# A change to a kernel

A Trainium2 kernel in raw Bass. Each change is traced through the code before it is run; then its result is given, and at the end why.

## The inputs

From the reference program:

~~~python
D_MODEL = 1024
BATCH = 1
SEQ = 512
DEPTH = 2
HEAD_DIM = 64
N_A_LAYERS = DEPTH // 2
N_B_LAYERS = DEPTH - N_A_LAYERS
MEM_LEN = 256
MEM_HEADS = 4
MEM_W = MEM_HEADS * HEAD_DIM
CONV_W = D_MODEL - MEM_W
CONV_K = 31
NSA_HEADS = (D_MODEL - MEM_W) // HEAD_DIM
NSA_W = NSA_HEADS * HEAD_DIM
NSA_KV_GROUPS = 2
HEADS_PER_GROUP = NSA_HEADS // NSA_KV_GROUPS
CMP_L = 32
CMP_STRIDE = 16
CMP_HID = 256
SEL_L = 64
N_SEL = 16
WIN = 512
Q_BLOCK = 128
D_FF = 4 * D_MODEL
KV_W = 6 * NSA_KV_GROUPS * HEAD_DIM
A_IN_W = 2 * CONV_W + MEM_W
B_IN_W = NSA_W + MEM_W + 3 * NSA_HEADS
DEPTH_2 = 1
RWKV_HEADS = 8
RWKV_WIDTH = RWKV_HEADS * HEAD_DIM
ATT_Q_HEADS = 8
ATT_KV_HEADS = 2
ATT_GROUP = ATT_Q_HEADS // ATT_KV_HEADS
ATT_WIDTH = ATT_Q_HEADS * HEAD_DIM
KV_WIDTH = ATT_KV_HEADS * HEAD_DIM
WINDOW = 128
BLOCK = 128
DECAY_LORA = 32
ICLR_LORA = 32
GATE_LORA = 96
D_FF_2 = 2816
N_BRANCH = 2
RMS_EPS = 1e-6
GN_EPS = 64e-5
ATT_COLS = ATT_WIDTH + 2 * KV_WIDTH
DEPTH_3 = 1
CHUNK = 64
def setup_inputs(seed=0):
    out = dict(first_inputs(seed))
    for name, value in second_inputs(seed + 1).items():
        if name != "x":
            out[name + "_2"] = value
    for name, value in third_inputs(seed + 2).items():
        if name != "x":
            out[name + "_3"] = value
    return out
def setup_inputs(seed=0):
    import zlib
    import numpy as np
    out = dict(_drawn_inputs(seed))
    spreads = {}
    factors = {'b_gate_b': 8.0, 'cmp_pe_k': 3.62, 'b_ada_3': 4.495, 'ssm_d_3': 5.839, 'b_glu_3': 6.192}
    for name, (base, spread) in spreads.items():
        noise = np.random.default_rng([zlib.crc32(name.encode()), seed]).standard_normal(out[name].shape)
        drawn = base * np.exp(spread * noise) if base else spread * noise
        out[name] = __import__('jax').numpy.asarray(drawn.astype(out[name].dtype))
    for name, factor in factors.items():
        out[name] = (out[name] * factor).astype(out[name].dtype)
    return out
~~~

## The kernel

This version passes the check below. Parts that the changes do not touch are left out, as marked.

~~~python
from contextlib import ExitStack
from typing import Callable, NamedTuple
import numpy as np
import concourse.bass as bass
from concourse import mybir
F = mybir.dt.float32
R = mybir.dt.float32r
I32 = mybir.dt.int32
ALU = mybir.AluOpType
ACT = mybir.ActivationFunctionType
AX = mybir.AxisListType
MUL, ADD, SUB, MAX, MIN = ALU.mult, ALU.add, ALU.subtract, ALU.max, ALU.min
class Clock:
# ... lines 14 to 17 left out
    def up(self, *name):
        self.n += self.by
        if name:
            self.mark(*name)
        return self.sem, self.by
# ... lines 23 to 26 left out
    def at(self, *name):
        return self.sem, (self.of.get(name, 0) if Clock.draft else self.of[name])
# ... lines 29 to 32 left out
class Ring:
    def __init__(self, tiles, former=None, at=0):
        self.former, self.at = former, at
        self.tiles, self.keys, self.n, self.given, self.slot = tiles, [], 0, {}, {}
    def take(self, *key):
# ... lines 38 to 43 left out
        free = (None, 0) if i < m else self.given.get(self.keys[i - m], (None, 0))
# ... lines 45 to 48 left out
    def last(self, m):
        return [self.given.get(key, (None, 0)) for key in self.keys[self.n - m:self.n]]
    def room(self, *key):
        i, m = (0 if Clock.draft else self.keys.index(key)), len(self.tiles)
        return self.given.get(self.keys[i - m], (None, 0)) if i >= m else (None, 0)
    def last_of(self, tile):
        i = self.n - 1 - (self.n - 1 - tile) % len(self.tiles)
        return self.given.get(self.keys[i], (None, 0))
    def of(self, *key):
        return self.slot.get(key, self.tiles[0]) if Clock.draft else self.slot[key]
    def give(self, clock, *key):
        up = clock.up(*key)
# ... lines 61 to 67 left out
    def then_inc(self, sem, by):
        return self
IDLE = Idle()
class Seq:
    def __init__(self, eng):
        self.eng, self.met = eng, {}
    def wait_ge(self, sem, v):
        if v > self.met.get(id(sem), 0):
            self.met[id(sem)] = v
            if self.eng is not None:
                self.eng.wait_ge(sem, v)
# ... lines 79 to 91 left out
    def f(self, out, src, func, bias=None, scale=1.0, accum=None):
        if self.eng is None:
            return IDLE
        kw = {} if accum is None else {"accum_out": accum}
        if bias is not None:
            kw["bias"] = bias
        return self.eng.activation(out, src, func, scale=scale, **kw)
# ... lines 99 to 101 left out
    def ts(self, out, a, s1, op0, s2=None, op1=None):
        if self.eng is None:
            return IDLE
        if op1 is None:
            return self.eng.tensor_scalar(out, a, s1, None, op0)
        return self.eng.tensor_scalar(out, a, s1, s2, op0, op1)
# ... lines 108 to 140 left out
class Net:
    NRAW, NSPL, PIECES = 3, 3, 12
    def __init__(self, nc, ctx, A, out):
# ... lines 144 to 146 left out
        self.P, self.C, self.D, self.G = Clock(sem("pe")), Clock(sem("act")), Clock(sem("dve")), Clock(sem("pool"))
# ... lines 148 to 153 left out
        self.raw = [sb(f"raw{i}", [128, 2048]) for i in range(self.NRAW)]
        self.lent_base = -(-nc.sbuf_base // 32) * 32
        self.whi = [sb(f"whi{i}", [128, 2048], R) for i in range(self.NSPL)]
# ... lines 157 to 172 left out
        self.raw_in = [Clock(sem(f"raw_in{i}"), 16) for i in range(self.NRAW)]
# ... lines 174 to 180 left out
        self.clocks = [self.P, self.C, self.D, self.G, *self.raw_in, *self.x_in, *self.small_in.values(),
# ... lines 182 to 186 left out
        self.split_at, self.pair_at, self.out_at, self.pair_first, self.out_first = {}, {}, {}, {}, {}
# ... lines 188 to 210 left out
    def restart(self):
        for x in (*self.clocks, *self.rings):
            x.restart()
        self.n_load = self.n_split = self.n_piece = self.n_pair = self.n_outs = self.ada_n = self.ada_d = 0
    def load(self, kind, src, kt, nw, after, gain=None):
# ... lines 216 to 219 left out
        return i, self.raw[i % self.NRAW][:, 0:kt * nw].rearrange("p (k n) -> p k n", k=kt)
    def slab(self, W, r0, kt, c0, nw, after=None, gain=None):
# ... lines 222 to 226 left out
        hi, lo = (t[q // 4 % self.NSPL][:, 0:kt * nw].rearrange("p (k n) -> p k n", k=kt) for t in (self.whi, self.wlo))
# ... lines 228 to 232 left out
    def pieces(self, n, align=1):
        while self.n_piece % align:
            self.piece_free[self.n_piece] = self.free_piece(self.n_piece)
# ... lines 236 to 238 left out
    def free_piece(self, q):
        return self.piece_free.get(q - self.PIECES, (None, 0))
    def piece(self, tiles, q):
        t = tiles[q // 4 % self.NSPL][:, 512 * (q % 4):512 * (q % 4) + 512]
        return t.rearrange("p (k n) -> p k n", k=4)
    BLOCKS = "A11", "A12", "S1", "S2", "A22", "S4", "S3"
    OPENS, CLOSES = (0, 1, 2, 4), (1, 4, 5, 6)
    def block_of(self, s, name):
        w = self.raw[self.pair_at[s][0] % self.NRAW][:, :].rearrange("p (k n) -> p k n", k=8)
        at = dict(A11=w[:, 0:4, 0:128], A12=w[:, 4:8, 0:128], A21=w[:, 0:4, 128:256], A22=w[:, 4:8, 128:256])
        four = lambda t: t[:, :].rearrange("p (k n) -> p k n", k=4)
        at.update(S3=at["A21"], S1=four(self.sums_t[0]), S2=four(self.sums_t[1]), S4=four(self.sums_t[2]))
        return at[name]
    def token_block(self, n, k):
        if n in (3, 4, 6):
            i = (3, 4, 6).index(n)
            return self.tok_t["hi"][i][:, k, :], self.tok_t["lo"][i][:, k, :]
        row, c = {0: (k, 0), 1: (4 + k, 0), 2: (k, 256), 5: (4 + k, 256)}[n]
        return self.ah[:, row, c:c + 256], self.al[:, row, c:c + 256]
    def pair_pe(self, e, key, W, c0, after=None, first=False):
        P, C, D = self.P, self.C, self.D
        src = W[0:1024, c0:c0 + 256].rearrange("(k p) n -> p k n", p=128)
        i, _ = self.load("pairs", src, 8, 256, after)
        s, self.n_pair = self.n_pair, self.n_pair + 1
        q = self.pieces(7)
        self.pair_at[s] = i, q
        banks = []
        for n in range(3):
            bank, free = self.ps.take(key, n)
            e.wait_ge(*free)
            banks.append(bank)
        a, c, b, m = banks[0][:, 0:256], banks[0][:, 256:512], banks[1][:, 0:256], banks[2][:, 0:256]
        for n, out in enumerate((b, a, c, b, m, c, b)):
            e.wait_ge(*D.at("low", s, n))
            if first and n in (2, 3, 4, 6):
                e.wait_ge(*D.at(key[0], "tokens", n))
            if n == 3:
                e.wait_ge(*C.at(key, "P1"))
            elif n == 5:
                e.wait_ge(*C.at(key, "P5"))
            elif n == 6:
                e.wait_ge(*C.at(key, "U2"))
            hi, lo = self.piece(self.whi, q + n), self.piece(self.wlo, q + n)
            for k in range(4):
                xh, xl = self.token_block(n, k)
                e.mm(out, hi[:, k, :], xh, k == 0 and n in self.OPENS, False)
                e.mm(out, hi[:, k, :], xl, False, False)
                t = e.mm(out, lo[:, k, :], xh, False, k == 3 and n in self.CLOSES)
            t.then_inc(*P.up(key, "product", n))
            self.piece_free[q + n] = P.now()
    def pair_sums_pool(self, g, s):
        G, D, b = self.G, self.D, lambda name: self.block_of(s, name)
        used = lambda name: D.at("low", s - 1, self.BLOCKS.index(name)) if s else (None, 0)
        g.wait_ge(*used("S1"))
        g.tt(b("S1"), b("A22"), b("A21"), ADD).then_inc(*G.up("sum", s, "S1"))
        g.wait_ge(*G.now())
        g.tt(b("S3"), b("A11"), b("A21"), SUB).then_inc(*G.up("sum", s, "S3"))
        g.wait_ge(*used("S2"))
        g.tt(b("S2"), b("S1"), b("A11"), SUB).then_inc(*G.up("sum", s, "S2"))
        g.wait_ge(*used("S4"))
        g.wait_ge(*G.now())
        g.tt(b("S4"), b("A12"), b("S2"), SUB).then_inc(*G.up("sum", s, "S4"))
    def outs_pe(self, e, name, g, down, kt, n0, T):
        P, u = self.P, g % 2
        src = down[512 * g:512 * g + 128 * kt, 128 * n0:128 * n0 + 256].rearrange("(k p) n -> p k n", p=128)
        i, _ = self.load("outs", src, kt, 256, None)
        o, self.n_outs = self.n_outs, self.n_outs + 1
        q = self.pieces(2)
        self.out_at[o] = i, q
        for j in range(2):
            bank, free = self.ps.take((name, "down", g), n0 + j)
            e.wait_ge(*free)
            e.wait_ge(*self.G.at("out low", o, j))
            hi, lo = self.piece(self.whi, q + j), self.piece(self.wlo, q + j)
            for k in range(kt):
                if n0 + j == 0:
                    e.wait_ge(*self.D.at(name, "h", g, k))
                xh, xl = T["hh"][:, u, k, :], T["hl"][:, u, k, :]
                e.mm(bank[:, :], hi[:, k, :], xh, k == 0, False)
                e.mm(bank[:, :], hi[:, k, :], xl, False, False)
                t = e.mm(bank[:, :], lo[:, k, :], xh, False, k == kt - 1)
            t.then_inc(*P.up((name, "down", g), n0 + j))
            self.piece_free[q + j] = P.now()
    def outs_split_pool(self, g, o):
# ... lines 323 to 335 stand in the diff
            a.wait_ge(*self.free_piece(q + n))
            a.wait_ge(*(self.raw_in[i % self.NRAW].at(i) if name[0] == "A" else self.G.at("sum", s, name)))
            a.f(self.piece(self.whi, q + n), self.block_of(s, name), ACT.Copy).then_inc(*self.C.up("high", s, n))
            yield
    def pair_low_dve(self, d, s):
        i, q = self.pair_at.get(s, (0, 0))
        for n, name in enumerate(self.BLOCKS):
            d.wait_ge(*self.C.at("high", s, n))
            d.tt(self.piece(self.wlo, q + n), self.block_of(s, name), self.piece(self.whi, q + n).bitcast(F),
                 SUB).then_inc(*self.D.up("low", s, n))
            self.raw_free[i] = self.D.now()
            yield
    def pair_parts_act(self, a, key, m1, m2, free1, free2):
        P, C = self.P, self.C
        X, Y, Z = (self.ps.of(key, n) for n in range(3))
        a.wait_ge(*P.at(key, "product", 0))
        a.wait_ge(*free1)
        a.f(m1[:, 0:256], Y[:, 0:256], ACT.Copy).then_inc(*C.up(key, "P1"))
        yield
        a.wait_ge(*P.at(key, "product", 2))
        a.wait_ge(*free2)
        a.f(m2[:, 256:512], X[:, 256:512], ACT.Copy).then_inc(*C.up(key, "P5"))
        yield
        a.wait_ge(*P.at(key, "product", 3))
        a.f(m1[:, 256:512], Y[:, 0:256], ACT.Copy).then_inc(*C.up(key, "U2"))
        yield
        a.wait_ge(*P.at(key, "product", 4))
        a.f(m2[:, 0:256], Z[:, 0:256], ACT.Copy).then_inc(*self.ps.give(C, key, 2))
        C.mark(key, "P4")
        yield
    def pair_first_dve(self, d, key, m1):
        d.wait_ge(*self.C.at(key, "U2"))
        d.wait_ge(*self.P.at(key, "product", 5))
        d.tt(m1[:, :], m1[:, :], self.ps.of(key, 0)[:, :], ADD).then_inc(*self.ps.give(self.D, key, 0))
    def pair_second_dve(self, d, key, m2):
        d.wait_ge(*self.C.at(key, "P4"))
        d.wait_ge(*self.P.at(key, "product", 6))
        m = m2[:, :].rearrange("p (h t) -> p h t", h=2)
        u = self.ps.of(key, 1)[:, 0:256].unsqueeze(1).to_broadcast([128, 2, 256])
        d.tt(m, m, u, ADD).then_inc(*self.ps.give(self.D, key, 1))
    def token_values(self):
        v, w = self.tok_t["v"]
        return v[:, :, 0:256], v[:, :, 256:512], w[:, :, 0:256], w[:, :, 256:512]
    def token_value_act(self, a, name, k, src, shift):
        a.f(self.tok_t["v"][k // 4][:, k % 4, :], src, ACT.Identity, bias=shift).then_inc(*self.C.up(name, "token value", k))
    def token_sums_dve(self, d, name):
        D, (v11, v12, v21, v22) = self.D, self.token_values()
        d.wait_ge(*self.C.at(name, "token value", 7))
        d.tt(v11, v12, v11, SUB).then_inc(*D.up(name, "sum of tokens", 2))
        d.tt(v12, v22, v12, SUB).then_inc(*D.up(name, "sum of tokens", 6))
        d.wait_ge(*D.now())
        d.tt(v22, v22, v11, SUB).then_inc(*D.up(name, "sum of tokens", 3))
        d.wait_ge(*D.now())
        d.tt(v21, v21, v22, SUB).then_inc(*D.up(name, "sum of tokens", 4))
    def token_parts(self, n):
        v11, v12, v21, v22 = self.token_values()
        src = {2: v11, 3: v22, 4: v21, 6: v12}[n]
        if n == 2:
            return src, self.ah[:, 0:4, 256:512], self.al[:, 0:4, 256:512]
        i = (3, 4, 6).index(n)
        return src, self.tok_t["hi"][i][:, :, :], self.tok_t["lo"][i][:, :, :]
    def tokens_high_act(self, a, name, n):
        src, hi, _ = self.token_parts(n)
        a.wait_ge(*self.D.at(name, "sum of tokens", n))
        a.f(hi, src, ACT.Copy).then_inc(*self.C.up(name, "tokens", n))
    def tokens_low_dve(self, d, name, n):
        src, hi, lo = self.token_parts(n)
        d.wait_ge(*self.C.at(name, "tokens", n))
        d.tt(lo, src, hi.bitcast(F), SUB).then_inc(*self.D.up(name, "tokens", n))
    def barrier(self, e, own, name, banks=False):
        own.mark("end", name)
        for other in (self.P, self.C, self.D):
            if other is not own and (banks or own is not self.P):
                e.wait_ge(*other.at("end", name))
    def ended(self, name):
        return lambda: [x.at("end", name) for x in (self.P, self.C, self.D)]
    def sync(self, s):
        for i, (kind, src, kt, nw, after, gain) in enumerate(self.loads):
            slot = i % self.NRAW
            if i >= self.NRAW:
                s.wait_ge(*self.raw_free.get(i - self.NRAW, (None, 0)))
# ... lines 417 to 419 left out
            dst = self.raw[slot][:, 0:kt * nw].rearrange("p (k n) -> p k n", k=kt)
            if i in self.u_before:
                self.load_u(s, self.u_before[i])
            s.dma(dst, src).then_inc(*self.raw_in[slot].up(i))
# ... lines 424 to 427 left out
    def gpsimd(self, g):
        G, j, pair, outs, stick = self.G, 0, 0, 0, True
        for i, (kind, src, kt, nw, after, gain) in enumerate(self.loads):
# ... lines 431 to 433 left out
            if kind not in ("split", "pairs", "outs"):
                continue
            m, slot = kt * nw, i % self.NRAW
            for w in after() if after else ():
                g.wait_ge(*w)
            g.wait_ge(*self.raw_in[slot].at(i))
# ... lines 440 to 443 left out
            if kind == "outs":
                self.outs_split_pool(g, outs)
                self.raw_free[i] = G.now()
                outs += 1
                continue
            q = self.split_at[j]
            raw, hi, lo = self.raw[slot], self.whi[q // 4 % self.NSPL], self.wlo[q // 4 % self.NSPL]
            for p in range(q, q + 4):
                g.wait_ge(*self.free_piece(p))
            if gain:
                for k in range(0, kt, 4):
                    w = raw[:, nw * k:nw * k + 4 * nw].rearrange("p (k n) -> p k n", k=4)
                    g.tt(w, w, gain(k).unsqueeze(2).to_broadcast([128, 4, nw]), MUL).then_inc(*G.up())
                g.wait_ge(*G.now())
            for c in range(0, m, 1024):
                s = slice(c, min(c + 1024, m))
                g.ts(hi[:, s], raw[:, s], 1.0, MUL, 0.0, ADD).then_inc(*G.up())
            g.wait_ge(*G.now())
            for c in range(0, m, 512):
                s = slice(c, min(c + 512, m))
                g.tt(lo[:, s], raw[:, s], hi[:, s].bitcast(F), SUB).then_inc(*G.up())
# ... lines 465 to 505 left out
    def lin_opening(self, e, parts, act, high, low, order=range(8), unread=0):
# ... lines 507 to 515 left out
        for k in order:
            ah, al = act(k)
            e.wait_ge(*high(k))
# ... lines 519 to 587 left out
    def root_act(self, a, name, n, d, eps, after, ring=None):
# ... lines 589 to 612 left out
    def running_sum_pe(self, e, name, after, ring=None):
# ... lines 614 to 617 left out
    def roots_pe(self, e, name, after, by_token, ring=None):
# ... lines 619 to 708 left out
        C = self.C
# ... lines 710 to 808 left out
    def attention_pe(self, e, name, units, T, ready, streams={}, blocks=0, lag=0, rings=None):
        P, (sr, tr) = self.P, rings or (self.ps, self.ps)
        for s in range(len(units) // 2 + 3 + lag):
# ... lines 812 to 817 left out
            if s == 0:
                self.stream(e, banks[0], streams.get(0, 0))
# ... lines 820 to 826 left out
            if 0 <= i < len(units) and units[i].get("tail") and units[i]["o"][6]:
# ... lines 828 to 839 left out
            for i in (2 * s - 4, 2 * s - 3):
                if 0 <= i < len(units):
# ... lines 842 to 844 left out
                    if i % 2 == 0:
                        self.stream(e, bank, streams.get(s, 0))
# ... lines 847 to 857 left out
            for j in range(len(pair[0][1]["v"]) if pair else 0):
                for i, u in pair:
# ... lines 860 to 864 left out
                    if end:
                        t.then_inc(*P.up(name, "v", i))
                        if ends and not u.get("tail"):
# ... lines 868 to 870 left out
    def attention_act(self, a, name, units, T, out, blocks=0, lag=0, rings=None):
        C, (sr, tr) = self.C, rings or (self.ps, self.ps)
        for s in range(len(units) // 2 + 3 + lag):
            pair = [i for i in (2 * s - 2, 2 * s - 1) if 0 <= i < len(units)]
            for i in pair:
# ... lines 876 to 882 left out
                if units[i].get("sink") is not None:
# ... lines 884 to 902 left out
    def attention_dve(self, d, name, units, T, out=None, between=None, blocks=0, lag=0, rings=None):
        D, (sr, tr) = self.D, rings or (self.ps, self.ps)
        for s in range(len(units) // 2 + 3 + lag):
            if between:
                between()
            for i in (2 * s, 2 * s + 1):
                if i < len(units):
# ... lines 910 to 914 left out
                    d.red(nm, sr.of(name, "s", i)[:, 0:u["nk"]], MAX, negate=True).then_inc(
                        *(D.up(name, "max", i) if u.get("sink") is None else D.up()))
                    if u.get("sink") is not None:
# ... lines 918 to 928 left out
            if 0 <= i < len(units):
# ... lines 930 to 932 left out
                if u.get("sink") is not None:
# ... lines 934 to 936 left out
                if u.get("guard"):
# ... lines 938 to 1045 left out
        P, C, D = self.P, self.C, self.D
# ... lines 1047 to 1133 left out
        P, C, D = self.P, self.C, self.D
# ... lines 1135 to 1187 left out
        P, C, D = self.P, self.C, self.D
# ... lines 1189 to 1290 left out
        P, C, D = self.P, self.C, self.D
# ... lines 1292 to 1368 left out
            k = next(centred, -1)
            if k >= 0:
                self.centre_dve(d, "cvmean", self.cv, self.cv, [k])
        self.attention_dve(d, "mem0", self.mem_units(0, self.aqm, 0, 0), self.mem_at, out, between)
        self.root_dve(d, "cvvar", 512)
        d.wait_ge(*D.now())
        for k in range(6):
            d.wait_ge(*C.at("cvvar", "sq", k))
            d.tt(self.cv[:, k, :], self.cv[:, k, :], self.rb[:, :], MUL).then_inc(*D.up("cvvar", "normed", k))
        D.mark("out0", "rb free")
        for j in range(6):
            d.wait_ge(*C.at("silu", j))
            d.tt(self.al[:, j, :], self.sq.of("silu", j)[:, :], self.ah[:, j, :].bitcast(F), SUB).then_inc(
                *self.sq.give(D, "silu", j))
        self.residual_dve(d, "out0", lambda n: 1.0, self.after_conf)
        self.barrier(d, D, "conf")
    def centre_dve(self, d, name, dst, src, tiles):
        for k in tiles:
            d.wait_ge(*self.P.at(name, "sum"))
            d.wait_ge(*self.C.at(name, "sum"))
            d.tt(dst[:, k, :], src[:, k, :], self.rb[:, :], ADD).then_inc(*self.D.up(name, "centred", k))
    def residual_dve(self, d, name, scale, nxt=None, squares=True):
        for n in range(8):
            d.wait_ge(*self.P.at(name, n))
            d.stt(self.x[:, n, :], self.ps.of(name, n)[:, :], scale(n), self.x[:, n, :], MUL, ADD).then_inc(
                *self.ps.give(self.D, name, n))
            self.D.mark(name, "x", n)
            if squares:
                self.tiles_dve(d, name, n, nxt)
    def mlp_groups(self, nt):
        return [list(range(g, min(g + 4, nt))) for g in range(0, nt, 4)]
    def ada_pe(self, e):
        i, self.ada_n = self.ada_n, self.ada_n + 1
        n, part = i // 3, i % 3
        if n >= 12:
            return
        if part < 2:
            src = self.A["w_ada_3"][0][512 * part:512 * part + 512, 512 * n:512 * n + 512]
            self.ada_at[n, part] = self.load("ada", src.rearrange("(k p) n -> p k n", p=128), 4, 512, None)
            return
        bank, free = self.ps.take("ada", n)
        e.wait_ge(*free)
        e.wait_ge(*self.D.at("ada part", n, 1))
        for m in range(4):
            t = e.mm(bank[:, m:m + 1], self.macc[:, 128 * m:128 * m + 128], self.ones[:, 0:1], True, True)
        t.then_inc(*self.P.up("ada", n))
    def ada_dve(self, d):
        D = self.D
        i, self.ada_d = self.ada_d, self.ada_d + 1
        n, part = i // 3, i % 3
        if n >= 12:
            return
        if part < 2:
            r, w = self.ada_at[n, part]
            d.wait_ge(*self.raw_in[r % self.NRAW].at(r))
            d.wait_ge(*self.C.at("mc"))
            if part == 0 and n:
                d.wait_ge(*self.P.at("ada", n - 1))
            for k in range(4):
                kk = 4 * part + k
                d.wait_ge(*D.now())
                if kk == 0:
                    t = d.ts(self.macc[:, :], w[:, k, :], self.mc[:, 0:1], MUL)
                else:
                    t = d.stt(self.macc[:, :], w[:, k, :], self.mc[:, kk:kk + 1], self.macc[:, :], MUL, ADD)
                t.then_inc(*(D.up() if k < 3 else D.up("ada part", n, part)))
            self.raw_free[r] = D.now()
            return
        d.wait_ge(*self.P.at("ada", n))
        d.tt(self.mods[:, 4 * n:4 * n + 4], self.ps.of("ada", n)[:, 0:4], self.p("b_ada", 4 * n, 4), ADD).then_inc(
            *self.ps.give(D, "ada", n))
    def mlp_pe(self, e, name, gate, up, down, nt, T, ada, between=None, opening=None, last=None, pairs=None):
        normed = lambda k: self.D.at(f"n{name}", k)
        groups = self.mlp_groups(nt)
        def paired(g):
            tiles, n = groups[g], 0
            for p0 in range(0, len(tiles), 2):
                for kind, W in (("gate", gate), ("value", up)):
                    self.pair_first.setdefault(name, self.n_pair)
                    self.pair_pe(e, (name, kind, g, p0), W[0], W[1] + 128 * tiles[p0], pairs, g == 1 and not p0 and kind == "gate")
# ... lines 1449 to 1454 stand in the diff
            if pairs and g:
                return paired(g)
            for p0 in range(0, len(groups[g]), 2):
                if opening and g == p0 == 0:
                    opening([((name, kind, 0, 0), 0, W[0], [W[1], W[1] + 128])
                             for kind, W in (("gate", gate), ("value", up))])
                    continue
                for kind, W in (("gate", gate), ("value", up)):
                    if W is not None:
                        later = (lambda: [normed(3 if opening else 7)]) if g or (gate and p0) else None
                        cols = [W[1] + 128 * c for c in groups[g][p0:p0 + 2]]
                        self.lin(e, (name, kind, g, p0), W[0], 0, 8, cols, self.xact, normed,
                                 between=None if g or p0 or (gate and kind == "value") else between, after=later,
                                 unread=5 if g == p0 == 0 and name in ("mlp0", "mlp1", "ffn2") and W is (gate or up) else 0)
        def second(g):
            u, end = g % 2, last and g == len(groups) - 1
            self.lin(e, (name, "down", g), down, 512 * g, len(groups[g]), [128 * n for n in range(8)],
                     lambda k: (T["hh"][:, u, k, :], T["hl"][:, u, k, :]),
                     lambda k: self.D.at(name, "h", g, k), False,
                     behind=(lambda n: self.sums_behind_pe(e, last, n)) if end else None)
        for g in range(len(groups) + 1):
            if g < len(groups):
                first(g)
                if g == len(groups) - 1 and not pairs:
                    self.P.mark("used", name)
                if ada:
                    self.ada_pe(e)
            if g and not (pairs and g < len(groups)):
                second(g - 1)
            if g and ada and g < len(groups):
                self.ada_pe(e)
    def relu_act(self, a, name, T, g, p0):
        for i in range(p0, p0 + 2):
            gt = T["gt"][i][:, :]
            a.wait_ge(*self.D.at(name, "relu", g, i))
            if g > 1:
                a.wait_ge(*self.P.at((name, "down", g - 2), 7))
            a.f(T["hh"][:, g % 2, i, :], gt, ACT.Square).then_inc(*self.C.up())
            a.wait_ge(*self.C.now())
            a.f(gt, gt, ACT.Square).then_inc(*self.C.up(name, "hh", g, i))
    def relu_dve(self, d, name, T, g, p0):
        for i in range(p0, p0 + 2):
            key = ((name, "value", g, p0), i - p0)
            d.wait_ge(*self.P.at(*key))
            if g:
                d.wait_ge(*self.D.at(name, "h", g - 1, i))
            d.stt(T["gt"][i][:, :], self.ps.of(*key)[:, :], 0.0, self.rb[:, :], MAX, MUL).then_inc(
                *self.ps.give(self.D, *key))
            self.D.mark(name, "relu", g, i)
        for i in range(p0, p0 + 2):
            d.wait_ge(*self.C.at(name, "hh", g, i))
            d.tt(T["hl"][:, g % 2, i, :], T["gt"][i][:, :], T["hh"][:, g % 2, i, :].bitcast(F), SUB).then_inc(
                *self.D.up(name, "h", g, i))
    def gated_act(self, a, name, T, g, pair, p0, rooted, amid=None):
        P, C, D = self.P, self.C, self.D
        for i in pair:
            key, gt = ((name, "gate", g, p0), i - p0), T["gt"][i][:, :]
            if rooted:
                a.wait_ge(*D.at(name, "rooted", g, i))
                a.f(gt, gt, ACT.Silu).then_inc(*C.up(name, "silu", g, i))
            else:
                a.wait_ge(*P.at(*key))
                if g:
                    a.wait_ge(*D.at(name, "made", g - 1, i))
                a.f(gt, self.ps.of(*key)[:, :], ACT.Silu).then_inc(*self.ps.give(C, *key))
                C.mark(name, "silu", g, i)
        if amid:
            amid()
        for i in pair:
            self.hidden_high_act(a, name, T, g, i)
    def hidden_high_act(self, a, name, T, g, i):
        if g > 1:
            a.wait_ge(*self.P.at((name, "down", g - 2), 7))
        a.wait_ge(*self.D.at(name, "made", g, i))
        a.f(T["hh"][:, g % 2, i, :], self.scr.of(name, "h", g, i)[:, :], ACT.Copy).then_inc(
            *self.C.up(name, "hh", g, i))
    def hidden_low_dve(self, d, name, T, g, i):
        d.wait_ge(*self.C.at(name, "hh", g, i))
        d.tt(T["hl"][:, g % 2, i, :], self.scr.of(name, "h", g, i)[:, :], T["hh"][:, g % 2, i, :].bitcast(F),
             SUB).then_inc(*self.scr.give(self.D, name, "h", g, i))
    def paired_silu_act(self, a, name, T, g, i):
        gt = T["gt"][i][:, :]
        a.wait_ge(*self.D.at(name, "gate", g, i))
# ... lines 1538 to 1543 stand in the diff
            high = self.pair_high_act(a, s)
            parts = self.pair_parts_act(a, (name, "gate", g, p0), *(T["gt"][i] for i in pair),
                                        *(D.at(name, "made", g - 1, i) for i in pair))
            some(high, 1)
            some(parts, 1)
            some(high, 2)
            if p0 or g > 1:
                for i in (p0 - 2, p0 - 1) if p0 else (2, 3):
                    self.hidden_high_act(a, name, T, g if p0 else g - 1, i)
            some(parts, 1)
            some(high, 2)
            some(parts, 1)
# ... lines 1556 to 1561 stand in the diff
            keys = [(name, "h", g, i) for i in pair]
            parts = self.pair_parts_act(a, (name, "value", g, p0), *(self.scr.of(*k) for k in keys),
                                        *(self.scr.room(*k) for k in keys))
            some(high, 2)
            some(parts, 1)
            for i in pair:
                self.paired_silu_act(a, name, T, g, i)
            some(parts, 1)
            some(high, 2)
            some(parts, 1)
# ... lines 1572 to 1577 stand in the diff
    def paired_dve(self, d, name, T, g, tiles, more, add):
        C, D, P, some, s = self.C, self.D, self.P, self.some, self.pair_first.get(name, 0) + 4 * (g - 1)
        def adds(g, n0, m):
            for n in range(n0, n0 + m):
                key = ((name, "down", g), n)
                d.wait_ge(*P.at(*key))
                d.wait_ge(*D.at(name, "sum", g - 1, n) if g else (None, 0))
                add(d, n, self.ps.of(*key), self.x[:, n, :]).then_inc(*self.ps.give(D, *key))
                D.mark(name, "sum", g, n)
        m, n = 8 // len(tiles), 0
        for p0 in range(0, len(tiles), 2):
            m1, m2 = T["gt"][p0], T["gt"][p0 + 1]
            s += 1
            low = self.pair_low_dve(d, s)
            if p0:
                adds(g - 1, n, m)
                n += m
            elif g > 1:
                adds(g - 2, 6, 2)
            some(low, 3)
            if p0 or g > 1:
                for i in (p0 - 2, p0 - 1) if p0 else (2, 3):
                    self.hidden_low_dve(d, name, T, g if p0 else g - 1, i)
            some(low, 2)
            self.pair_first_dve(d, (name, "gate", g, p0), m1)
            D.mark(name, "gate", g, p0)
            some(low, 1)
            self.pair_second_dve(d, (name, "gate", g, p0), m2)
            D.mark(name, "gate", g, p0 + 1)
            run(low)
            s += 1
            last = not more and p0 + 2 == len(tiles)
            low = iter(()) if last else self.pair_low_dve(d, s)
            up = [self.scr.take(name, "h", g, i)[0] for i in (p0, p0 + 1)]
            adds(g - 1, n, m)
            n += m
            some(low, 4)
            self.pair_first_dve(d, (name, "value", g, p0), up[0])
            some(low, 1)
            d.wait_ge(*C.at(name, "silu", g, p0))
            d.wait_ge(*D.now())
            d.tt(up[0][:, :], m1[:, :], up[0][:, :], MUL).then_inc(*D.up(name, "made", g, p0))
            self.pair_second_dve(d, (name, "value", g, p0), up[1])
            d.wait_ge(*C.at(name, "silu", g, p0 + 1))
            d.wait_ge(*D.now())
            d.tt(up[1][:, :], m2[:, :], up[1][:, :], MUL).then_inc(*D.up(name, "made", g, p0 + 1))
            run(low)
        if not more:
            for i in (p0, p0 + 1):
                adds(g - 1, n, 1)
                n += 1
                self.hidden_low_dve(d, name, T, g, i)
            adds(g - 1, n, 8 - n)
    def gated_dve(self, d, name, T, g, pair, p0, rooted, amid=None):
        P, C, D = self.P, self.C, self.D
        if rooted:
            for i in pair:
                key = ((name, "gate", g, p0), i - p0)
                d.wait_ge(*P.at(*key))
                if g:
                    d.wait_ge(*D.at(name, "made", g - 1, i))
                d.tt(T["gt"][i][:, :], self.ps.of(*key)[:, :], self.rb[:, :], MUL).then_inc(*self.ps.give(D, *key))
                D.mark(name, "rooted", g, i)
        for i in pair:
            s, free = self.scr.take(name, "h", g, i)
            key = ((name, "value", g, p0), i - p0)
            d.wait_ge(*free)
            d.wait_ge(*P.at(*key))
            d.wait_ge(*C.at(name, "silu", g, i))
            d.tt(s[:, :], T["gt"][i][:, :], self.ps.of(*key)[:, :], MUL).then_inc(*self.ps.give(D, *key))
            if rooted:
                d.wait_ge(*D.now())
                d.tt(s[:, :], s[:, :], self.rb[:, :], MUL).then_inc(*D.up())
            D.mark(name, "made", g, i)
        if amid:
            amid()
        for i in pair:
            self.hidden_low_dve(d, name, T, g, i)
    def mlp_act(self, a, name, gated, nt, T, rooted, squares, nxt, extra=None, pairs=False):
        groups = self.mlp_groups(nt)
        for g in range(len(groups)):
# ... lines 1659 to 1663 left out
            if pairs:
# ... lines 1665 to 1667 left out
                high = self.pair_high_act(a, self.pair_first.get(name, 0))
                self.some(high, 4)
                def amid():
                    a.wait_ge(*self.P.at((name, "value", 0, 2), 1))
                    self.tokens_high_act(a, name, 2)
                    run(high)
# ... lines 1674 to 1683 left out
        C = self.C
# ... lines 1685 to 1700 left out
        C, D = self.C, self.D
# ... lines 1702 to 1723 left out
    def mlp_dve(self, d, name, gated, nt, T, add, rooted, squares, ada, nxt, turns=None, amid=None, pairs=False):
        P, C, D = self.P, self.C, self.D
        groups = self.mlp_groups(nt)
        for g in range(len(groups) + 1):
# ... lines 1728 to 1730 left out
            if pairs and g == 0:
                self.gated_dve(d, name, T, 0, (0, 1), 0, rooted)
                self.token_sums_dve(d, name)
                low = self.pair_low_dve(d, self.pair_first.get(name, 0))
# ... lines 1735 to 1806 left out
    def hidden_pe(self, e, name, v, W1):
# ... lines 1808 to 1812 left out
        for k0 in (0, 8):
            src = W1[128 * k0:128 * k0 + 1024, 0:256].rearrange("(k p) n -> p k n", p=128)
            r, w = self.load("whole", src, 8, 256, None)
            e.wait_ge(*self.raw_in[r % self.NRAW].at(r))
# ... lines 1817 to 1824 left out
        P, C, T = self.P, self.C, self.cmp_t
# ... lines 1826 to 1857 left out
        C, kb = self.C, self.cmp_t["kb"]
# ... lines 1859 to 1869 left out
        P, C, D = self.P, self.C, self.D
# ... lines 1871 to 1876 left out
        P, C = self.P, self.C
# ... lines 1878 to 1898 left out
        C, D, T = self.C, self.D, self.cmp_t
# ... lines 1900 to 1930 left out
    def gained_dve(self, d, c0):
        i = self.query_load.get(c0, 0)
        d.wait_ge(*self.raw_in[i % self.NRAW].at(i))
        for k in range(8):
            w = self.raw[i % self.NRAW][:, 256 * k:256 * k + 256]
# ... lines 1936 to 1938 left out
        P, C, D, A = self.P, self.C, self.D, self.A
# ... lines 1940 to 1988 left out
        P, C, D, A, T = self.P, self.C, self.D, self.A, self.cmp_t
# ... lines 1990 to 2051 left out
        P, C, D = self.P, self.C, self.D
# ... lines 2053 to 2108 left out
        at = self.act_tiles(dict(**{f"p{i}": [512] for i in range(self.NP)},
                                 **{f"pt{i}": [512] for i in range(self.NT)}, st=[self.NSM, 4, 2]))
# ... lines 2111 to 2118 left out
        for tiles in order:
# ... lines 2120 to 2141 left out
    def ffn2_act(self, a, name, nxt):
# ... lines 2143 to 2145 left out
        self.mlp_act(a, name, True, 22, self.mlp1_t[0], True, name == "ffn1", nxt,
                     (lambda g: {2: self.ssm_sines_act, 3: self.ssm_cosines_act}.get(g, lambda a: None)(a))
# ... lines 2148 to 2176 left out
        units, kT, at = [], self.swa_k, self.m2["at"]
# ... lines 2178 to 2189 left out
        P, C, D, A, m = self.P, self.C, self.D, self.A, self.m2
# ... lines 2191 to 2230 left out
        P, C, D, A, m = self.P, self.C, self.D, self.A, self.m2
# ... lines 2232 to 2289 left out
        P, C, D, m = self.P, self.C, self.D, self.m2
# ... lines 2291 to 2342 left out
    def load_constants(self):
        at, rwc = self.load("const", self.A["rwc"].rearrange("p (k n) -> p k n", k=1), 1, NRWC, None)
        self.rwc_at, self.rwc = at, rwc[:, 0, :]
        self.wl_at, self.wl = self.load("const", self.A["lora"].rearrange("p (k n) -> p k n", k=2), 2, 512, None)
        d1 = self.raw[self.wl_at % self.NRAW][:, 1024:2048].rearrange("p (a b) -> p a b", b=64)
        self.wkv_t["D"] = [self.wkv_t["D"][0], d1]
    def constants(self, e):
        e.wait_ge(*self.raw_in[self.rwc_at % self.NRAW].at(self.rwc_at))
    def factors(self, e):
        e.wait_ge(*self.raw_in[self.wl_at % self.NRAW].at(self.wl_at))
# ... lines 2353 to 2382 left out
    def high_of_branch_act(self, a, name, T, br, src, tiles=range(4)):
        for k in tiles:
            a.f(T["hi"][br][:, k, :], src[:, k, :], ACT.Copy).then_inc(*self.C.up(name, "hi part", br, k))
    def low_of_branch_dve(self, d, name, T, br, src, tiles=range(4)):
# ... lines 2387 to 2395 left out
    def merge_pe(self, e, name, T, Ws, after, between=None):
# ... lines 2397 to 2515 left out
        at = lambda o, n, m: self.macc[:, o:o + n * m].rearrange("p (a b) -> p a b", b=m)
# ... lines 2517 to 2621 left out
        D, C, T = self.D, self.C, self.fin
# ... lines 2623 to 2708 left out
        D, C, T = self.D, self.C, self.ln1
# ... lines 2710 to 2797 left out
        D, C, T = self.D, self.C, self.ln2
# ... lines 2799 to 2817 left out
        P, C, D, A, m = self.P, self.C, self.D, self.A, self.m3
# ... lines 2819 to 2850 left out
        P, C, D, A, m = self.P, self.C, self.D, self.A, self.m3
# ... lines 2852 to 2896 left out
        P, C, D, m = self.P, self.C, self.D, self.m3
# ... lines 2898 to 2939 left out
        P, C, D, T, m = self.P, self.C, self.D, self.st_t, self.m3
# ... lines 2941 to 2982 left out
        P, C, D, T, m = self.P, self.C, self.D, self.st_t, self.m3
# ... lines 2984 to 3022 left out
        P, C, D, T = self.P, self.C, self.D, self.st_t
# ... lines 3024 to 3052 left out
    def stick_pool(self, g):
        P, C, D, G, T = self.P, self.C, self.D, self.G, self.st_t
# ... lines 3055 to 3169 left out
        C, D, m, tmp, step = self.C, self.D, self.m3, self.setup_tmp, self.step
# ... lines 3171 to 3283 left out
        P, C, D, t, out = self.P, self.C, self.D, self.tab_t, self.tab_out
# ... lines 3285 to 3293 left out
        P, C, D, t, out = self.P, self.C, self.D, self.tab_t, self.tab_out
# ... lines 3295 to 3331 left out
    def ssm_pe(self, e, s):
        P, C, D = self.P, self.C, self.D
# ... lines 3334 to 3345 left out
        if j is not None:
# ... lines 3347 to 3349 left out
            XT = self.raw[at % self.NRAW][:, :].rearrange("p (q b r n) -> p q b r n", q=4, b=2, r=2)
# ... lines 3351 to 3353 left out
            e.wait_ge(*self.raw_in[at % self.NRAW].at(at))
# ... lines 3355 to 3362 left out
        if j is not None:
            at, U4 = {i: table(j, i) for i in (1, 2)}, self.U4[j]
            TM = self.raw[at[1] % self.NRAW][:, :].rearrange("p (q b n) -> p q b n", q=4, b=2)
            WC = self.raw[at[2] % self.NRAW][:, :].rearrange("p (r q n) -> p r q n", r=2, q=4)
            b, free = self.st_m.take("ssm", j, "y")
            e.wait_ge(*free)
            for i in (1, 2):
                e.wait_ge(*self.raw_in[at[i] % self.NRAW].at(at[i]))
# ... lines 3371 to 3384 left out
        P, C = self.P, self.C
# ... lines 3386 to 3495 left out
        self.P, self.C, self.D = net.P, net.C, net.D
# ... lines 3497 to 3501 left out
        e, net, P, C, D, T, m = self.e, self.net, self.P, self.C, self.D, self.T, self.net.m2
# ... lines 3503 to 3548 left out
        tiles = dict(AR=T["AR"][q], BK=T["BK"])
# ... lines 3550 to 3564 left out
        e, net, P, C, D, T = self.e, self.net, self.P, self.C, self.D, self.T
# ... lines 3566 to 3589 left out
        e, net, P, C, D, T, v = self.e, self.net, self.P, self.C, self.D, self.T, self.net.m2["v"]
# ... lines 3591 to 3621 left out
        e, net, P, C, D, T = self.e, self.net, self.P, self.C, self.D, self.T
# ... lines 3623 to 3648 left out
        e, net, P, C, D, T = self.e, self.net, self.P, self.C, self.D, self.T
# ... lines 3650 to 3723 left out
        self.P, self.C, self.D = net.P, net.C, net.D
# ... lines 3725 to 3728 left out
        a, net, C, D, P, T = self.a, self.net, self.C, self.D, self.P, self.T
# ... lines 3730 to 3746 left out
        a, net, C, T, t = self.a, self.net, self.C, self.T, self.net.tok(q)
# ... lines 3748 to 3757 left out
        a, net, C, P, T = self.a, self.net, self.C, self.P, self.T
# ... lines 3759 to 3767 left out
        a, net, C, T = self.a, self.net, self.C, self.T
# ... lines 3769 to 3774 left out
        a, net, C, T = self.a, self.net, self.C, self.T
# ... lines 3776 to 3786 left out
        a, net, C, T = self.a, self.net, self.C, self.T
# ... lines 3788 to 3798 left out
        a, net, C, D = self.a, self.net, self.C, self.D
# ... lines 3800 to 3823 left out
        self.P, self.C, self.D = net.P, net.C, net.D
# ... lines 3825 to 3830 left out
        d, net, C, D, T, m, t = self.d, self.net, self.C, self.D, self.T, self.net.m2, self.net.tok(q)
# ... lines 3832 to 3850 left out
        d, net, C, D, T, t = self.d, self.net, self.C, self.D, self.T, self.net.tok(q)
# ... lines 3852 to 3867 left out
        d, C, D, P, T = self.d, self.C, self.D, self.P, self.T
# ... lines 3869 to 3887 left out
        d, net, C, D, T, m, t = self.d, self.net, self.C, self.D, self.T, self.net.m2, self.net.tok(q)
# ... lines 3889 to 3909 left out
        d, net, C, D, P, T = self.d, self.net, self.C, self.D, self.P, self.T
# ... lines 3911 to 3933 left out
        d, net, C, D, P, T = self.d, self.net, self.C, self.D, self.P, self.T
# ... lines 3935 to 3992 left out
        d, net, C, D, P, T, m = self.d, self.net, self.C, self.D, self.P, self.T, self.net.m2
# ... lines 3994 to 4028 left out
        at = slice(128 * p, 128 * p + 128)
# ... lines 4030 to 4072 left out
    at, o = {}, 0
    for n, w in items:
        at[n] = (o, w)
# ... lines 4076 to 4197 left out
~~~

## The check

Each version is built for the chip and then run in the instruction-level simulator with its race detector on. The run must end, and the outputs must be finite and agree with the reference within bounds. A version can fail by a data race, a semaphore race, a deadlock, NaN or inf, wrong values, a read of memory that it has not written, or a refusal by the build. The simulator fills memory that was never written with NaN and refuses most reads of bytes that still belong to an earlier tile.

## Change 1, to the kernel above

~~~diff
--- before.py
+++ after.py
@@ -323,13 +323,17 @@
         i, q = self.out_at[o]
         raw = self.raw[i % self.NRAW][:, 0:1024].rearrange("p (k n) -> p k n", k=4)
         for j in range(2):
-            g.wait_ge(*self.free_piece(q + j))
-            g.ts(self.piece(self.whi, q + j), raw[:, :, 128 * j:128 * j + 128], 1.0, MUL, 0.0, ADD).then_inc(
-                *self.G.up("out high", o, j))
-        for j in range(2):
-            g.wait_ge(*self.G.at("out high", o, j))
+            g.wait_ge(*self.C.at("out high", o, j))
             g.tt(self.piece(self.wlo, q + j), raw[:, :, 128 * j:128 * j + 128], self.piece(self.whi, q + j).bitcast(F),
                  SUB).then_inc(*self.G.up("out low", o, j))
+    def outs_high_act(self, a, o):
+        i, q = self.out_at.get(o, (0, 0))
+        raw = self.raw[i % self.NRAW][:, 0:1024].rearrange("p (k n) -> p k n", k=4)
+        a.wait_ge(*self.raw_in[i % self.NRAW].at(i))
+        for j in range(2):
+            a.wait_ge(*self.free_piece(q + j))
+            a.f(self.piece(self.whi, q + j), raw[:, :, 128 * j:128 * j + 128], ACT.Copy).then_inc(
+                *self.C.up("out high", o, j))
     def pair_high_act(self, a, s):
         i, q = self.pair_at.get(s, (0, 0))
         for n, name in enumerate(self.BLOCKS):
@@ -1449,6 +1453,7 @@
                     if g == len(groups) - 1 and p0 + 2 == len(tiles) and kind == "value":
                         self.P.mark("used", name)
                     for n in range(n, n + 8 // len(tiles), 2):
+                        self.out_first.setdefault(name, self.n_outs)
                         self.outs_pe(e, name, g - 1, down, len(groups[g - 1]), n, T)
                     n += 2
         def first(g):
@@ -1538,6 +1543,11 @@
         a.f(gt, gt, ACT.Silu).then_inc(*self.C.up(name, "silu", g, i))
     def paired_act(self, a, name, T, g, tiles, more):
         D, some, s = self.D, self.some, self.pair_first.get(name, 0) + 4 * (g - 1)
+        o = self.out_first.get(name, 0) + 4 * (g - 1)
+        def outs(o):
+            for o in range(o, o + 4 // len(tiles)):
+                self.outs_high_act(a, o)
+            return o + 1
         for p0 in range(0, len(tiles), 2):
             pair = (p0, p0 + 1)
             s += 1
@@ -1556,6 +1566,7 @@
             some(high, 1)
             some(parts, 1)
             run(high)
+            o = outs(o)
             s += 1
             last = not more and p0 + 2 == len(tiles)
             high = iter(()) if last else self.pair_high_act(a, s)
@@ -1572,6 +1583,7 @@
             some(high, 1)
             some(parts, 1)
             run(high)
+            o = outs(o)
         if not more:
             for i in pair:
                 self.hidden_high_act(a, name, T, g, i)
~~~

### Trace

1. The hunks, in order.
 - `outs_split_pool`: the Pool copy into `whi` (with its `free_piece` wait and its "out high" mark on G) goes; the Pool subtraction into `wlo` now waits on `self.C.at("out high", o, j)`.
 - New `outs_high_act(a, o)`: waits on `raw_in`, then on `free_piece(q + j)`, copies `raw[:, :, 128*j:128*j+128]` into `piece(self.whi, q + j)` on the Scalar engine, and marks "out high" on C.
 - `paired` in `mlp_pe`: records `out_first[name]` before the first `outs_pe`.
 - `paired_act`: a base index `o` and a helper `outs(o)`.
 - `paired_act`: a call `o = outs(o)` after the first `run(high)` and another after the second `run(high)`.

2. Operands of the new copy. The input is an fp32 SBUF slice [128, 4, 128] of `raw`; the output is the float32r `whi` piece [128, 4, 128]. `pair_high_act` writes the same kind of piece with `ACT.Copy`, and the Trainium skill's ScalarE page lists a plain copy among what that engine does in SBUF. PSUM is not involved. The operand shapes agree: `piece` splits 512 columns into k = 4 by 128. For kt = 2 the extra k rows would be stale raw bytes, but the removed Pool instruction read exactly the same slice, so the range read does not grow. Nothing illegal is seen here.

3. Index arithmetic. `outs(o)` loops `range(o, o + 4 // len(tiles))`. With four tiles that is one load per call; p0 takes 0 and 2, with two calls each, so four loads per group. On the other side, `for n in range(n, n + 8 // len(tiles), 2)` gives range(n, n+2, 2), one `outs_pe` per kind, 2 kinds by 2 values of p0 = four. With two tiles: `4 // 2` = 2 per call and two calls = four, against range(n, n+4, 2) = two per kind = four. The base `out_first + 4 * (g - 1)` therefore agrees. `return o + 1` returns the last loop value plus one, which is right. The names line up with `self.out_at[o]` and with the `outs` counter in `gpsimd`.

4. Waits that went with the removed block. The `free_piece` wait moves to ACT. The Pool write of `wlo` for piece q+j no longer has it directly, but it waits on C "out high" o, j, which ACT issues after its own `free_piece` wait. So the `wlo` slot is protected through that chain. The raw slot is released by `self.raw_free[i] = G.now()` after the "out low" pair, and each "out low" follows the ACT read of the same half, so the release also covers the new ACT reader. PE waits on `self.G.at("out low", o, j)`, which follows "out high". The data orderings close.

5. The order of loads. `pair_pe` calls `self.load("pairs", ...)` and `outs_pe` calls `self.load("outs", ...)`. In `paired`, both sit in the body of the loop over kind. For g = 1, with pair_first = 0 and out_first = 0 as relative numbers, the sequence is: pair 0 (gate, p0 = 0), outs 0, pair 1 (value, p0 = 0), outs 1, pair 2 (gate, p0 = 2), outs 2, pair 3, outs 3. `gpsimd` walks `for i, (...) in enumerate(self.loads)`, so Pool's issue order follows it: sums of pair 0, split of outs 0, sums of pair 1, split of outs 1, and so on. The branch that handles "pairs" falls in the left-out lines 440 to 443; the printed loop is in list order, and `pair_sums_pool` is the only printed producer of "sum" marks.

6. The order on ACT, first trip. `paired_act` at g = 1 begins with s = 0 + 4*0 = 0, then `s += 1` gives s = 1, and `high = self.pair_high_act(a, s)` is the split of pair 1, one pair ahead of the parts being evacuated (gate, which is pair 0). The high split of pair 0 was made at g = 0 by `pair_high_act(a, self.pair_first.get(name, 0))`. In this half the seven steps of `high` are drawn as 1, 2, 2, 1 and then `run(high)` takes the rest. Only after `run(high)` comes `o = outs(o)` with o = 0. So on ACT: all of high(1), then out high 0.

7. Question: does high(1) need anything that Pool does after outs 0? `BLOCKS` = A11, A12, S1, S2, A22, S4, S3. For n = 2, name S1: `self.G.at("sum", s, name)` with s = 1, since `name[0] == "A"` is false. That mark is made by `g.tt(b("S1"), ...)...G.up("sum", s, "S1")` in `pair_sums_pool` for pair 1. By step 5 that is behind `outs_split_pool(g, 0)` on Pool's queue.

8. Now the Pool side. `outs_split_pool` for o = 0 opens with `g.wait_ge(*self.C.at("out high", 0, 0))`. That C value is raised by `outs_high_act(a, 0)`, which by step 6 is behind the S1 wait on ACT. The cycle is: Pool holds at C "out high" 0 until ACT passes high(1); ACT holds at G "sum" 1 S1 until Pool passes outs 0. The waits are instructions in each engine's own stream, and the PSUM page of the Trainium skill says the ScalarE and GpSimdE queues are strict FIFO; neither can step over its wait.

9. Could another increment satisfy either wait? G and C are counters numbered in program order by `Clock.up`. The value for "sum" 1 S1 is above the two "out low" 0 values, which come earlier on Pool, so the count cannot reach it. The value for "out high" 0 on C counts ACT's own marks, including "high" 1, 2 to 6, none of which can fire. Slots do not rescue it: the raw ring of three may hold pair 0, outs 0 and pair 1 together, and the loads are not the blocked party. Before the change, Pool made "out high" itself and needed no ACT mark, so it went on to the sums of pair 1.

10. The other engines. PE finishes what it can of pair 0 and then holds at "out low" 0, 0; DVE holds at C "high" 1, 2 in `pair_low_dve`. They add waiters but no way out. The second half repeats the pattern: high(2) precedes out high 1 on ACT while outs 1 precedes the sums of pair 2 on Pool.

11. Weighing. Steps 2 to 4 found no fault in data, space or indices. Steps 6 to 8 find a closed wait cycle between Pool and ACT, on every schedule, at the first paired group of the first MLP that uses pairs. The forecast is that the version hangs there before any wrong value could be seen.

Verdict before the run: it deadlocks (chance of passing: 3 in 100).

### Result

The version deadlocked.

~~~text
DeadlockException: Deadlock detected!
simulate(): machine quiescent with 44 timeline(s) still parked — deadlock:
  core 0 I-16736: parked on SemWait { wait: SyncWait { sync_type: semaphore, id: 101, ant_name: Some("act"), wait_mode: sem_ge_imm, wait_value: Some(1370), wait_reg: None }, receive_overhead_ns: 29 }
  core 0 I-21844: parked on SemWait { wait: SyncWait { sync_type: semaphore, id: 103, ant_name: Some("pool"), wait_mode: sem_ge_imm, wait_value: Some(1384), wait_reg: None }, receive_overhead_ns: 8 }
~~~

## Trying a fix

Steps 6 to 8 found it. The wait for pool 1384 is likely ACT's for "sum" S1. Both `outs(o)` calls must precede the next pair's high split; one placement cures both halves.

~~~diff
--- before.py
+++ after.py
@@ -1550,4 +1550,5 @@
             return o + 1
         for p0 in range(0, len(tiles), 2):
+            o = outs(o)
             pair = (p0, p0 + 1)
             s += 1
@@ -1584,5 +1585,4 @@
             some(parts, 1)
             run(high)
-            o = outs(o)
         if not more:
             for i in pair:
~~~

ACT now runs outs 0, high(1), outs 1, high(2), the order in which Pool runs splits and sums, so neither waits on a later step of the other. Call counts stay the same. The new risk is that `free_piece` is awaited earlier: it names products 4 and 5 of the pair before, whose parts ACT has already evacuated. With two tiles it also names earlier outs, whose inputs are ready by then. Left-out ring sizes and Pool work remain the doubt. Chance of passing: 83 in 100.

The patched version passed the check.

The run confirms that the new order of the calls cures the fault in the check; it was not run on a chip. The patch moves one call only: the call after the first `run(high)` stays and now serves the next loads. The copy stays on ACT. The try's "must precede the next pair's high split" is too strict: A11 and A12 await no sum, so the order is first needed at S1, and by the code a call before the first `some(high, 2)` in the gate half, in place of the one at the top of the loop, would do too (not run). The forecast's "products 4 and 5 of the pair before" fails for the first pair, which has none. By `pieces(7)` and `pieces(2)`, with two tiles the waits also name product 6 of the pair before, which the forecast leaves out.

## Why change 1 failed

Where two in-order engines wait for each other's marks, neither may wait for a mark that the other makes only behind a wait for a later mark of the first. The rule comes from the code's two issue orders, `self.loads` for Pool and the draws in `paired_act` for ACT, and from the strict FIFO queues of step 8.

In the earlier passing kernel, Pool made "out high" itself. The hang page lists unsatisfiable semaphore waits as a cause, so a chip would hang too (not run).

The trace in hindsight. The forecast was right, by the real cause. Steps 6 to 8 decided it.

Step 10 is false: "PE finishes what it can of pair 0 and then holds at "out low" 0, 0". PE cannot start product 5 of pair 0. That product waits on `C.at(key, "P5")`, and ACT stops at S1 in `some(high, 2)`, after only the first part, P1, was drawn. `outs_pe` for outs 0 is never reached on PE. The cycle is unaffected.

Step 5 rests partly on the left-out "pairs" branch of `gpsimd`, as it says. The runs support that order: the patched version changes only where ACT makes the `outs` calls, and it passed. The message does not say which group hung.

To carry over. When a step of work moves from one in-order engine to another and the first engine now waits for it, compare where each engine issues it relative to the other waits between the two, here `outs` against the "sum" marks that `pair_high_act` needs.
